# A change to a kernel

A Trainium2 kernel in raw Bass. Each change is traced through the code before it is run; then its result is given, and at the end why.

## The inputs

From the reference program:

~~~python
D_MODEL = 1024
BATCH = 1
SEQ = 256
DEPTH = 2
HEAD_DIM = 64
A_HEADS = 8
A_KV_HEADS = 2
A_WIDTH = A_HEADS * HEAD_DIM
A_KV_WIDTH = A_KV_HEADS * HEAD_DIM
IDX_HEADS = 4
IDX_DIM = 64
IDX_SCALE = (IDX_HEADS * IDX_DIM) ** -0.5
TOPK_MAX = 256
POOL_WINDOWS = (2, 4, 8, 16)
POOL_GROUP = 128
POOL_WIDTH = POOL_GROUP * len(POOL_WINDOWS)
EVEN_MIX_WIDTH = A_WIDTH + POOL_WIDTH
EVEN_IN_COLS = A_WIDTH + 2 * A_KV_WIDTH + IDX_HEADS * IDX_DIM + IDX_DIM + IDX_HEADS + POOL_WIDTH
C_HEADS = 16
C_WIDTH = C_HEADS * HEAD_DIM
D_FF = -(-8 * D_MODEL // (3 * 256)) * 256
N_EVEN = (DEPTH + 1) // 2
N_ODD = DEPTH // 2
Q_BLOCK = 128
EPS = 1e-6
DEPTH_2 = 1
RET_HEADS = 4
RET_DK = 128
RET_DV = 256
RET_CHUNK = 128
ROPE_BASE = 10000.0
MOBA_HEADS = 8
MOBA_DH = 64
MOBA_BLOCK = 256
MOBA_TOPK = 3
MOBA_QBLOCK = 64
FFN_HIDDEN = ((8 * D_MODEL + 3 * 256 - 1) // (3 * 256)) * 256
RET_QK = RET_HEADS * RET_DK
RET_V = RET_HEADS * RET_DV
MOBA_W = MOBA_HEADS * MOBA_DH
RMS_EPS = 1e-6
def setup_inputs(seed=0):
    out = dict(first_inputs(seed))
    for name, value in second_inputs(seed + 1).items():
        if name != "x":
            out[name + "_2"] = value
    return out
def setup_inputs(seed=0):
    import zlib
    import numpy as np
    out = dict(_drawn_inputs(seed))
    spreads = {}
    factors = {'ev_q_norm_g': 5.926,
     'ev_k_norm_g': 5.84,
     'norm1_w_2': 6.104,
     'q_norm_w_2': 8.0,
     'k_norm_w_2': 8.0,
     'norm2_w_2': 5.477}
    for name, (base, spread) in spreads.items():
        noise = np.random.default_rng([zlib.crc32(name.encode()), seed]).standard_normal(out[name].shape)
        drawn = base * np.exp(spread * noise) if base else spread * noise
        out[name] = __import__('jax').numpy.asarray(drawn.astype(out[name].dtype))
    for name, factor in factors.items():
        out[name] = (out[name] * factor).astype(out[name].dtype)
    return out
~~~

## The kernel

This version passes the check below. Parts that the changes do not touch are left out, as marked.

~~~python
from contextlib import ExitStack
import concourse.bass as bass
from concourse import mybir
import numpy as np
F32 = mybir.dt.float32
F32R = mybir.dt.float32r
ALU = mybir.AluOpType
ACT = mybir.ActivationFunctionType
AX_X = mybir.AxisListType.X
P = 128
SEQ = 256
NT = SEQ // P
D = 1024
KD = D // P
HD = 64
FF = 2816
FC = 256
# ... lines 18 to 24 left out
RET_HEADS = 4
# ... lines 26 to 30 left out
UNIT = 2048
RING = 3
SETS = SET_A, SET_B, SET_C = (0, 1), (2, 3), (4, 5)
TALL_MID = (2, 3, 4, 5)
TALL_ENDS, TALL_SPLIT = (6, 7, 0, 1), (0, 1, 4, 5)
XT_BANKS = ((6, 7), (2, 3))
E_LB, M_LB = (0, 1), ((4, 5), (6, 7))
KW_BANK, KW_T_BANK = 4, 5
PT_BANK = 6
# ... lines 40 to 51 stand in the diff
            order += [("P", p, 7), ("U", p + 2, 0), ("P", p, 4), ("D", p + 1), ("U", p + 2, 1), ("D", p), ("D", p + 2)]
    return order
FFN_ORDER = ffn_order()
FFN_UNITS = len(FFN_ORDER)
FFN_AT = {name: i for i, name in enumerate(FFN_ORDER)}
DOWNS = [name[1] for name in FFN_ORDER if name[0] == "D"]
DOWN_SEQ = {c: i for i, c in enumerate(DOWNS)}
CONST_COLS = {}
# ... lines 60 to 65 left out
def constants():
    c = np.zeros((P, CONST_N), np.float32)
    def put(name, a):
        at, n = CONST_COLS[name]
        c[:, at:at + n] = np.asarray(a, np.float32).reshape(P, n)
# ... lines 71 to 78 left out
    src, dst = t[:, None], t[None, :]
    bands = []
    for w in (2, 4, 8, 16):
        full = np.where((dst >= src) & (dst - src < w), 1.0 / np.minimum(dst + 1, w), 0.0) - np.eye(SEQ)
# ... lines 83 to 86 left out
    for h in range(RET_HEADS):
        full = np.where(dst >= src, np.exp(np.maximum(dst - src, 0) * lg[h]), 0.0)
# ... lines 89 to 96 left out
def program(nc, x, norm_mix_g, norm_ffn_g, ev_w_in, ev_w_out, ev_q_norm_g, ev_k_norm_g, ev_pool_w,
# ... lines 98 to 103 left out
    def add_wide(w, c0, n=512):
        at = len(units)
        units.extend([wide_src(w, c0, n, 0), wide_src(w, c0, n, 4)])
        return at
    def add_tall(w, pairs):
        at = len(units)
# ... lines 110 to 112 left out
    def add_ffn():
        at = len(units)
# ... lines 115 to 123 left out
    U_FFN = [add_ffn()]
# ... lines 125 to 138 left out
    FFN_W = [(ffn_w1[0], ffn_w3[0], ffn_w2[0]), (ffn_w1[1], ffn_w3[1], ffn_w2[1]),
# ... lines 140 to 142 left out
    FFN_NORM = (1, 3, 6)
    with ExitStack() as ctx:
        def sb(name, shape, dt=F32):
            return ctx.enter_context(nc.sbuf_tensor(name, shape, dt))
        def sem(name):
            return ctx.enter_context(nc.semaphore(name))
# ... lines 149 to 153 left out
        xh = sb("xh", [P, KD, SEQ], F32R)
        xl = sb("xl", [P, KD, SEQ], F32R)
        mh = sb("mh", [P, KD, SEQ], F32R)
        ml = sb("ml", [P, KD, SEQ], F32R)
        gains = sb("gains", [P, D])
# ... lines 159 to 167 left out
        psum = ctx.enter_context(nc.psum_tensor("psum", [P, 8, 512], F32))
        def const(name):
            at, n = CONST_COLS[name]
            return cst[:, at:at + n]
# ... lines 172 to 200 left out
        class Carve:
            def __init__(self, at=0):
                self.at = at
            def __call__(self, n):
                self.at += n
                assert self.at <= 14 * 1024, self.at
                return arena[:, self.at - n:self.at]
        def blocks(ap, n):
            return ap.rearrange("p (t n) -> p t n", t=n)
        take = Carve()
        f_silu, f_hidden = blocks(take(NT * FC), NT), blocks(take(NT * FC), NT)
        X11, X12, X22, X21, XT1, XT2 = (take(UNIT) for _ in range(6))
# ... lines 213 to 220 stand in the diff
        SOFTMAX_END = take.at
        e_sq = blocks(take(NT * 512), NT)
        e_kk = blocks(take(NT * P), NT)
        e_kw = take(SEQ)[0:KI_COLS, :]
# ... lines 225 to 251 left out
        gate_a = blocks(take(NT * D), NT)
# ... lines 253 to 255 left out
        gate_b = blocks(take(NT * D), NT)
        r_qT = gate_b[:, 0, :].rearrange("p (j t) -> p j t", j=4)
        r_kT = gate_b[:, 1, :].rearrange("p (j t) -> p j t", j=4)
        r_v = blocks(take(NT * D), NT)
        r_gate = blocks(take(NT * D), NT)
# ... lines 261 to 275 left out
        high_ready, low_ready, unit_used = sem("high_ready"), sem("low_ready"), sem("unit_used")
# ... lines 277 to 280 left out
        xn_ready, xT_ready, xh_ready, xl_ready = sem("xn_ready"), sem("xT_ready"), sem("xh_ready"), sem("xl_ready")
        x_added = sem("x_added")
        wide_ready = [sem("wide_ready_a"), sem("wide_ready_b"), sem("wide_ready_c")]
        tall_part = sem("tall_part")
        silu_ready, hidden_ready = sem("silu_ready"), sem("hidden_ready")
        hiddenT_ready, gh_ready, gl_ready = sem("hiddenT_ready"), sem("gh_ready"), sem("gl_ready")
# ... lines 287 to 292 stand in the diff
        c12_ready, c22_ready, c21_ready = sem("c12_ready"), sem("c22_ready"), sem("c21_ready")
        pair_silu, pair_hidden = sem("pair_silu"), sem("pair_hidden")
        headT_ready, headT_copied = sem("headT_ready"), sem("headT_copied")
        kw_copied, kw_ready = sem("kw_copied"), sem("kw_ready")
# ... lines 297 to 319 left out
        def bank(b, c0=0, c1=512):
            return psum[:, b, c0:c1]
# ... lines 322 to 329 left out
        def nth(k, t, q):
            return 4 * k + (t + 2 * q if k == 0 else 2 * t + q) + 1
# ... lines 332 to 357 left out
        def step_done(eng, f, c, t):
            if t:
                eng.wait_ge(unit_used, U_FFN[f] + FFN_AT["U", c, 1] + 1)
# ... lines 361 to 363 left out
                eng.wait_ge(wide_ready[ss], before + ((len(PLAIN) - 1) * f + PLAIN.index(c) if c else f + 1))
        def step_set(c):
            return 0 if c else 2
        def plain_seq(f, c):
# ... lines 368 to 375 stand in the diff
            if c in PLAIN:
                return f_hidden[:, 0, :], f_hidden[:, 1, :]
            return (f_half, f_C21[:, 0:FC]) if c in PAIRS else (f_C12[:, 0:FC], f_C22[:, 0:FC])
        def landed_count(n):
# ... lines 380 to 401 left out
        def _(sp):
            def ring_slot_free(n):
                m = RING_AT[n]
                if m >= RING:
                    sp.wait_ge(low_ready, RING_UNITS[m - RING] + 1)
                return m % RING
            def load(n):
                r = ring_slot_free(n)
                for k0, cols, src in units[n]:
                    rows = src.shape[0] // P
                    dst = raw[:, r, k0 * cols:(k0 + rows) * cols].rearrange("p (k c) -> p k c", k=rows)
                    done = first_half_in[HALVED.index(n)] if n in HALVED and k0 == 0 else landed[r]
                    sp.dma_start(dst, src.rearrange("(k p) c -> p k c", p=P)).then_inc(done, 16)
            def up_quarter(f, dst, c, second, done):
                dst = dst.rearrange("p (k c) -> p k c", k=4)
                for j in range(2):
                    src = FFN_W[f][j][second * 4 * P:(second + 1) * 4 * P, c * FC:(c + 1) * FC]
                    sp.dma_start(dst[:, :, j * FC:(j + 1) * FC], src.rearrange("(k p) c -> p k c", p=P)).then_inc(done, 16)
            def load_up(f, c, second):
                r = ring_slot_free(U_FFN[f] + FFN_AT["U", c, second])
                up_quarter(f, raw[:, r, :], c, second, landed[r])
            def load_down(f, c):
                r = ring_slot_free(U_FFN[f] + FFN_AT["D", c])
                for j in range(2):
                    sp.dma_start(raw[:, r, j * D:(j + 1) * D], FFN_W[f][2][c * FC + j * P:c * FC + (j + 1) * P, :]
                                 ).then_inc(landed[r], 16)
            def load_ffn(f):
                n0 = U_FFN[f]
                p = PAIRS[0]
# ... lines 431 to 434 left out
                sp.wait_ge(low_ready, ARENA_FREE[f])
                up_quarter(f, X11, p, 0, x11_in)
                up_quarter(f, X12, p + 1, 0, x12_in)
                load_down(f, 0)
                up_quarter(f, X22, p + 1, 1, x22_in)
                up_quarter(f, X21, p, 1, x21_in)
                load_down(f, 1)
                for p in PAIRS[:-1]:
                    def after_low(*unit):
                        sp.wait_ge(low_ready, n0 + FFN_AT[unit] + 1)
                    load_up(f, p + 2, 0)
                    after_low("P", p, 5)
                    up_quarter(f, X11, p + 3, 0, x11_in)
                    load_up(f, p + 2, 1)
# ... lines 449 to 458 stand in the diff
                load_up(f, p + 2, 0)
                load_down(f, p + 1)
                load_up(f, p + 2, 1)
                load_down(f, p)
# ... lines 463 to 493 left out
        def _(pool):
# ... lines 495 to 501 left out
            def row_rstd(k, e):
                for t in range(NT):
                    i = 2 * k + t
                    pool.wait_ge(sumsq_ready, 2 * e + t + 1)
                    nc.gpsimd.tensor_scalar(msq[:, i:i + 1], sumsq[:, i:i + 1], 1.0 / D, EPS,
                                            ALU.mult, ALU.add).then_inc(msq_ready, 1)
# ... lines 508 to 523 left out
            def split_low(n):
                pool.wait_ge(high_ready, n + 1)
                pool.wait_ge(low_ready, n)
                nc.gpsimd.tensor_tensor(low[:, n % RING, :], raw[:, n % RING, :], high[:, n % RING, :].bitcast(F32), ALU.subtract
                                        ).then_inc(low_ready, 1)
# ... lines 529 to 547 left out
            for t in range(NT):
                pool.wait_ge(gn_var_ready, t + 1)
                nc.gpsimd.tensor_scalar(gn_var[:, t, :], gn_mv[:, t, :, 1], 1.0, GN_EPS,
                                        ALU.mult, ALU.add).then_inc(gn_step, 1)
# ... lines 552 to 556 left out
        def _(act):
            def split_high(n):
# ... lines 559 to 565 left out
                nc.scalar.activation(high[:, n % RING, 0:cols], raw[:, r, 0:cols], ACT.Copy).then_inc(high_ready, 1)
            def block_high(n, src):
                act.wait_ge(unit_used, n - RING + 1)
                nc.scalar.activation(high[:, n % RING, :], src, ACT.Copy).then_inc(high_ready, 1)
            def split_high_halves(n):
# ... lines 571 to 574 left out
                nc.scalar.activation(high[:, r, 0:UNIT // 2], raw[:, r, 0:UNIT // 2], ACT.Copy).then_inc(first_half_high, 1)
                act.wait_ge(landed[r], 32 * (n // RING + 1) - 16)
                nc.scalar.activation(high[:, r, UNIT // 2:], raw[:, r, UNIT // 2:], ACT.Copy).then_inc(high_ready, 1)
            def x_high(k, e, dst=xh, amid={}):
                for t in range(NT):
                    for q in range(2):
                        if (t, q) in amid:
                            split_high(amid[t, q])
                        act.wait_ge(xT_ready, nth(k, t, q))
# ... lines 584 to 608 left out
            def headT_copy(event, dst, src, gain):
                act.wait_ge(headT_ready, event)
                nc.scalar.activation(dst, src, ACT.Copy, scale=gain).then_inc(headT_copied, 1)
# ... lines 612 to 625 left out
            def softmax_T(a, h):
# ... lines 627 to 630 left out
                nc.scalar.activation(probsT_of(a, j)[:, h % 2, :], bank(t_bank(a, j) + h % 2, 0, TRI), ACT.Copy
                                     ).then_inc(probsT_copied, 1)
            def softmax_out(a, j):
                act.wait_ge(pv_ready, 4 * a + j + 1)
                nc.scalar.activation(blocks(mh[:, j, :], NT), pv_out(a, j, slice(None)), ACT.Copy).then_inc(pv_high, 1)
# ... lines 636 to 641 left out
            def ffn(f):
                n0 = U_FFN[f]
                r0, r1 = x_rstd(FFN_NORM[f], 0), x_rstd(FFN_NORM[f], 1)
                def gated(c, t):
# ... lines 646 to 648 left out
                    nc.scalar.activation(f_silu[:, t, :], bank(SETS[step_set(c)][t], 0, FC), ACT.Silu,
                                         scale=x_rstd(FFN_NORM[f], t)).then_inc(silu_ready, 1)
                def hiddenT(c):
                    s = DOWN_SEQ[c]
                    act.wait_ge(hiddenT_ready, down_seq(f, c) + 1)
                    if s >= 2:
                        act.wait_ge(unit_used, n0 + FFN_AT["D", DOWNS[s - 2]] + 1)
                    nc.scalar.activation(gh[:, s % 2], bank(6).rearrange("p (k n) -> p k n", k=2), ACT.Copy).then_inc(gh_ready, 1)
                def up(c, second):
                    split_high(n0 + FFN_AT["U", c, second])
                def down(c):
                    split_high(n0 + FFN_AT["D", c])
                def pair_product_done(p, i):
                    act.wait_ge(unit_used, n0 + FFN_AT["P", p, i] + 1)
                def high_b11(p):
                    act.wait_ge(x11_in, 32 * pair_seq(f, p) + 32)
                    block_high(n0 + FFN_AT["P", p, 1], X11)
                def high_b21(p):
                    act.wait_ge(x21_in, 32 * pair_seq(f, p) + 32)
                    block_high(n0 + FFN_AT["P", p, 2], X21)
                def high_b22(p):
# ... lines 670 to 676 stand in the diff
                    pair_product_done(p, 2)
                    nc.scalar.activation(f_half, bank(0, 0, FC), ACT.Silu, scale=r0).then_inc(pair_silu, 1)
                def silu_of(p, c, ready):
                    act.wait_ge(ready, pair_seq(f, p) + 1)
                    nc.scalar.activation(c[:, 0:FC], c[:, 0:FC], ACT.Silu).then_inc(pair_silu, 1)
                def pair_begin(p):
                    w = downs_within(p)
                    if p > PAIRS[0]:
                        hiddenT(w[0])
# ... lines 686 to 701 stand in the diff
                    up(p + 2, 0)
                    silu_c11(p)
                    high_t(p, 7)
                    up(p + 2, 1)
                    silu_of(p, f_C12, c12_ready)
                    high_t(p, 4)
# ... lines 708 to 711 left out
                    down(p + 1)
                def last_pair_end(p):
                    high_t(p, 7)
                    silu_c11(p)
                    up(p + 2, 0)
                    high_t(p, 4)
                    silu_of(p, f_C12, c12_ready)
                    silu_of(p, f_C22, c22_ready)
                    down(p + 1)
                    hiddenT(p + 1)
                    up(p + 2, 1)
                    silu_of(p, f_C21, c21_ready)
                    down(p)
                    hiddenT(p)
                    gated(p + 2, 0)
# ... lines 727 to 742 stand in the diff
                    pair_end(p)
                pair_begin(PAIRS[-1])
                last_pair_end(PAIRS[-1])
                split_high(n0 + FFN_UNITS)
                split_high(n0 + FFN_UNITS + 1)
            act.dma_start(gains[P - 1:P, :], NORM_G[0].rearrange("(o n) -> o n", o=1)).then_inc(first_gain_in, 16)
            act.dma_start(ident, consts[:, 0:P]).then_inc(ident_in, 16)
            for t, q in FIRST_ORDER:
                if q:
                    split_high(t)
                act.wait_ge(xT_ready, nth(0, t, q))
                nc.scalar.activation(xh[:, 4 * q:4 * q + 4, t * P:(t + 1) * P],
                                     bank(XT_BANKS[t][q]).rearrange("p (k n) -> p k n", k=4), ACT.Copy).then_inc(xh_ready, 1)
            split_high_halves(U_KVQI)
            act.wait_ge(unit_used, U_KI + 2)
            nc.scalar.activation(e_kw, psum[0:KI_COLS, KW_BANK, 0:SEQ], ACT.Copy).then_inc(kw_copied, 1)
            split_high_halves(U_KVQI + 1)
            act.wait_ge(ident_in, 16)
            nc.scalar.activation(identr[:], ident, ACT.Copy).then_inc(masks_ready, 1)
# ... lines 762 to 765 left out
            for t in range(NT):
                act.wait_ge(kw_ready, 1)
                kw = bank(KW_T_BANK, t * P, t * P + KI_COLS)
                nc.scalar.activation(e_kk[:, t, :].rearrange("p (r d) -> p r d", r=2),
                                     kw[:, 0:HD].unsqueeze(1).to_broadcast([P, 2, HD]), ACT.Copy, scale=x_rstd(0, t)
                                     ).then_inc(ki_copied, 1)
                nc.scalar.activation(idx_w[:, t, :], kw[:, HD:KI_COLS], ACT.Copy, scale=x_rstd(0, t)
# ... lines 773 to 775 left out
            for t in range(NT):
                nc.scalar.activation(e_vqi[:, t, :], bank(SET_A[t], P, 512), ACT.Copy, scale=x_rstd(0, t)).then_inc(vqi_copied, 1)
# ... lines 778 to 789 left out
            nc.scalar.activation(e_pm.rearrange("p (b j) n -> p b (j n)", b=2), psum[:, 4:6, :], ACT.Copy).then_inc(pooled_copied, 1)
# ... lines 791 to 795 left out
            nc.scalar.activation(mh[:, 4:8, :].rearrange("p (b j) n -> p b (j n)", b=2), psum[:, 6:8, :], ACT.Copy
# ... lines 797 to 836 left out
            def stick_aT(p):
# ... lines 838 to 840 left out
                nc.scalar.activation(o_aT[:, p % A_RING], psum[:, A_T_BANK:A_T_BANK + 2, 0:TRI], ACT.Copy).then_inc(aT_copied, 1)
# ... lines 842 to 875 left out
            U = U_P2[0]
# ... lines 877 to 920 left out
            for t in range(NT):
                for q in range(2):
                    act.wait_ge(retT_ready, 2 * t + q + 1)
                    nc.scalar.activation(xh[:, 4 * q:4 * q + 4, t * P:(t + 1) * P],
                                         bank(2 + 2 * t + q).rearrange("p (k n) -> p k n", k=4), ACT.Copy).then_inc(ret_high, 1)
# ... lines 926 to 936 left out
        def _(dve):
            def split_low(n):
# ... lines 939 to 942 left out
                nc.vector.tensor_tensor(low[:, n % RING, 0:cols], raw[:, RING_AT[n] % RING, 0:cols],
                                        high[:, n % RING, 0:cols].bitcast(F32), ALU.subtract).then_inc(low_ready, 1)
            def block_low(n, src):
                dve.wait_ge(high_ready, n + 1)
                nc.vector.tensor_tensor(low[:, n % RING, :], src, high[:, n % RING, :].bitcast(F32), ALU.subtract
                                        ).then_inc(low_ready, 1)
            def split_low_halves(n):
                i, r = HALVED.index(n), n % RING
                dve.wait_ge(first_half_high, i + 1)
                nc.vector.tensor_tensor(low[:, r, 0:UNIT // 2], raw[:, r, 0:UNIT // 2], high[:, r, 0:UNIT // 2].bitcast(F32),
                                        ALU.subtract).then_inc(first_half_low, 1)
                dve.wait_ge(high_ready, n + 1)
                nc.vector.tensor_tensor(low[:, r, UNIT // 2:], raw[:, r, UNIT // 2:], high[:, r, UNIT // 2:].bitcast(F32),
                                        ALU.subtract).then_inc(low_ready, 1)
            def half(h):
                return slice(h * 512, (h + 1) * 512)
            def x_low(k, t, q, hi=xh, lo=xl):
                dve.wait_ge(xh_ready, nth(k, t, q))
                s = (slice(None), slice(4 * q, 4 * q + 4), slice(t * P, (t + 1) * P))
                nc.vector.tensor_tensor(lo[s], bank(XT_BANKS[t][q]).rearrange("p (k n) -> p k n", k=4),
                                        hi[s].bitcast(F32), ALU.subtract).then_inc(xl_ready, 1)
# ... lines 964 to 981 left out
            def residual(unit, end, banks):
                def add(t, h):
# ... lines 984 to 998 left out
            def head_sums(events, heads):
                for e in events:
                    dve.wait_ge(head_sq, e + 1)
                    sq = (e_sq if e < 4 else m_sq)[:, e % 2, 0:heads * HD]
                    nc.vector.tensor_reduce(head_ss[:, e, 0:heads], sq.rearrange("p (h d) -> p h d", h=heads),
                                            AX_X, ALU.add).then_inc(head_sum, 1)
                    dve.wait_ge(head_sum, e + 1)
                    nc.vector.tensor_scalar(head_ms[:, e, 0:heads], head_ss[:, e, 0:heads], 1.0 / HD, EPS,
                                            ALU.mult, ALU.add).then_inc(head_ms_ready, 1)
            def head_scale(e, src, dst, heads, k):
                dve.wait_ge(head_rs_ready, e + 1)
                return nc.vector.scalar_tensor_tensor(out=dst, in0=src, scalar=x_rstd(k, e % 2), in1=heads, op0=ALU.mult, op1=ALU.mult)
            def softmax_max(a, h, lb):
# ... lines 1012 to 1015 left out
                if a:
                    if h >= 4:
                        dve.wait_ge(probsT_ready, 8 + h - 3)
                    for t, (c0, c1) in enumerate(((0, P), (P, TRI))):
                        nc.vector.tensor_tensor_reduce(probs_of(a, h // 2)[:, b, c0:c1], bank(lb[b], c0, c1), causal[:, c0:c1],
                                                       -1.0, -MASKED, ALU.add, ALU.min, row_max[:, b, t:t + 1]
# ... lines 1022 to 1034 left out
            def softmax_out(a, j):
                dve.wait_ge(pv_high, 4 * a + j + 1)
                nc.vector.tensor_tensor(blocks(ml[:, j, :], NT), pv_out(a, j, slice(None)), blocks(mh[:, j, :].bitcast(F32), NT),
                                        ALU.subtract).then_inc(pv_low, 1)
# ... lines 1039 to 1044 left out
            def ffn(f):
                n0 = U_FFN[f]
                r0, r1 = x_rstd(FFN_NORM[f], 0), x_rstd(FFN_NORM[f], 1)
                def gated(c, t):
# ... lines 1049 to 1051 left out
                    nc.vector.scalar_tensor_tensor(out=f_hidden[:, t, :], in0=bank(SETS[step_set(c)][t], FC, 2 * FC),
                                                   scalar=x_rstd(FFN_NORM[f], t), in1=f_silu[:, t, :],
                                                   op0=ALU.mult, op1=ALU.mult).then_inc(hidden_ready, 1)
                def hiddenT(c):
                    b = DOWN_SEQ[c] % 2
                    dve.wait_ge(gh_ready, down_seq(f, c) + 1)
                    nc.vector.tensor_tensor(gl[:, b], bank(6).rearrange("p (k n) -> p k n", k=2), gh[:, b].bitcast(F32),
                                            ALU.subtract).then_inc(gl_ready, 1)
                def up(c, second):
                    split_low(n0 + FFN_AT["U", c, second])
# ... lines 1062 to 1068 stand in the diff
                def t1(p):
                    dve.wait_ge(x11_in, 32 * pair_seq(f, p) + 32)
                    dve.wait_ge(x12_in, 32 * pair_seq(f, p) + 32)
                    nc.vector.tensor_tensor(XT1, X12, X11, ALU.subtract).then_inc(t_ready, 1)
# ... lines 1073 to 1100 stand in the diff
                    nc.vector.tensor_tensor(f_C12, bank(7), f_s1, ALU.add).then_inc(u2_ready, 1)
                def c12(p):
                    pair_product_done(p, 3)
                    dve.wait_ge(u2_ready, pair_seq(f, p) + 1)
                    nc.vector.tensor_tensor(f_C12, bank(1), f_C12, ALU.add).then_inc(c12_ready, 1)
                def u3_and_c22(p):
                    pair_product_done(p, 7)
                    nc.vector.tensor_tensor(f_C21, bank(7), f_s1, ALU.add).then_inc(u3_ready, 1)
                    dve.wait_ge(u3_ready, pair_seq(f, p) + 1)
                    dve.wait_ge(s5_ready, pair_seq(f, p) + 1)
                    nc.vector.tensor_tensor(f_C22, f_C21, f_C22, ALU.add).then_inc(c22_ready, 1)
                def c21(p):
                    pair_product_done(p, 4)
                    nc.vector.scalar_tensor_tensor(out=f_C21, in0=bank(7), scalar=r1, in1=f_C21, op0=ALU.mult, op1=ALU.add
                                                   ).then_inc(c21_ready, 1)
                def gate_c11(p):
                    dve.wait_ge(pair_silu, 4 * pair_seq(f, p) + 1)
                    nc.vector.scalar_tensor_tensor(out=f_half, in0=bank(0, FC, 2 * FC), scalar=r0, in1=f_half,
                                                   op0=ALU.mult, op1=ALU.mult).then_inc(pair_hidden, 1)
                def gate_of(p, c, nth_silu):
                    dve.wait_ge(pair_silu, 4 * pair_seq(f, p) + nth_silu)
                    nc.vector.tensor_tensor(c[:, 0:FC], c[:, FC:], c[:, 0:FC], ALU.mult).then_inc(pair_hidden, 1)
                def pair_begin(p):
                    w = downs_within(p)
                    if p > PAIRS[0]:
                        hiddenT(w[0])
# ... lines 1127 to 1149 stand in the diff
                    gate_of(p, f_C12, 2)
                    t1(p + 3)
                    low_of(p, 4)
                    u3_and_c22(p)
                    low_of(p + 3, 1)
                    gate_of(p, f_C22, 3)
                    gated(p + 2, 0)
# ... lines 1157 to 1164 stand in the diff
                    gate_c11(p)
                    up(p + 2, 0)
                    c12(p)
                    gate_of(p, f_C12, 2)
                    u3_and_c22(p)
                    low_of(p, 4)
                    gate_of(p, f_C22, 3)
                    down(p + 1)
                    hiddenT(p + 1)
                    up(p + 2, 1)
                    c21(p)
                    gate_of(p, f_C21, 4)
                    hiddenT(p)
                    down(p)
                    gated(p + 2, 0)
# ... lines 1180 to 1204 stand in the diff
                pair_begin(PAIRS[-1])
                last_pair_end(PAIRS[-1])
                split_low(n0 + FFN_UNITS)
                return residual(n0, n0 + FFN_UNITS, TALL_MID)
# ... lines 1209 to 1244 left out
            def topk(t):
                k = (t + 1) * P
                return slice(t * P, t * P + k), causal[:, t * P:t * P + k], e_score[:, 0:k]
            def topk_scores(t):
                cols, mask, score = topk(t)
                dve.wait_ge(rel_ready, t + 1)
                for h in range(IDX_HEADS):
                    step(nc.vector.scalar_tensor_tensor(out=score, in0=e_rel[:, t, h, 0:(t + 1) * P], scalar=idx_w[:, t, h:h + 1],
                                                        in1=score if h else mask, op0=ALU.mult, op1=ALU.add))
# ... lines 1254 to 1282 left out
            dve.wait_ge(low_ready, U_EOUT + 1)
# ... lines 1284 to 1299 left out
            add = ffn(0)
# ... lines 1301 to 1338 left out
            add = ffn(1)
# ... lines 1340 to 1343 left out
            U = U_P2[0]
            for j in range(2 * len(U_P2)):
# ... lines 1346 to 1352 left out
                if last and c in (3, 4):
# ... lines 1354 to 1356 left out
                    for t in range(NT):
                        chunk_done(dve, unit, t)
                        src = bank(SETS[s][t]).rearrange("p (h x d) -> p h x d", h=RET_HEADS, x=2)
# ... lines 1360 to 1370 left out
                        nc.vector.tensor_tensor(r_tok[:, t, c - 3, :], r_tok[:, t, c - 3, :], r_half[:, t, :], ALU.add).then_inc(roped, 1)
# ... lines 1372 to 1406 left out
            for t in range(NT):
                for q in range(2):
                    dve.wait_ge(ret_high, 2 * t + q + 1)
                    s = (slice(None), slice(4 * q, 4 * q + 4), slice(t * P, (t + 1) * P))
                    nc.vector.tensor_tensor(xl[s], bank(2 + 2 * t + q).rearrange("p (k n) -> p k n", k=4),
                                            xh[s].bitcast(F32), ALU.subtract).then_inc(ret_low, 1)
# ... lines 1413 to 1437 left out
            add = ffn(2)
# ... lines 1439 to 1442 left out
        def _(pe):
# ... lines 1444 to 1448 left out
            def wait_x(k, t, q):
                pe.wait_ge(xl_ready, nth(k, t, q))
            def wide_unit(n, second, banks, cols, done, xk=None, mid=None, free=(), bank_free=None):
# ... lines 1452 to 1454 left out
                else:
                    pe.wait_ge(low_ready, n + 1)
                for t in range(NT):
# ... lines 1458 to 1463 left out
                    for k in range(4):
                        kk = 4 * second + k
                        if halved and t == 0 and k == 2:
                            pe.wait_ge(low_ready, n + 1)
# ... lines 1468 to 1484 left out
            def tall_unit(n, sh, sl, k0, banks, start, stop, mid=None, xk=None, late=None):
                pe.wait_ge(low_ready, n + 1)
                order = [(k, h) for h in range(2) for k in range(2)] if stop else [(k, h) for k in range(2) for h in range(2)]
# ... lines 1488 to 1505 left out
            def xT(k, parts):
                for t, q in parts:
                    pe.wait_ge(xn_ready, nth(k, t, q))
                    transposes(XT_BANKS[t][q], [xn[:, t, (4 * q + j) * P:(4 * q + j + 1) * P] for j in range(4)], xT_ready)
            XT_LATE, XT_BEFORE, XT_MID = ((0, 0), (0, 1)), ((1, 0),), ((1, 1),)
            def softmax_logits(lb, qT, kT, masked):
                for t, (c0, c1) in ((1, (P, TRI)), (0, (0, P))):
                    for e in range(2):
                        rows = slice(e * HD, (e + 1) * HD)
# ... lines 1515 to 1528 left out
            def softmax_pv(a, j, v):
                pe.wait_ge(probsT_copied, 8 * a + 2 * j + 2)
                for q, b, i in ((0, 0, 0), (1, 0, 1), (1, 1, 2)):
                    for e in range(2):
                        dst = pv_out(a, j, slice(e * HD, (e + 1) * HD))[:, q, :]
# ... lines 1534 to 1536 left out
            def ffn(f, xk, late=None):
                n0 = U_FFN[f]
                def hiddenT(c):
                    if c in PLAIN:
                        pe.wait_ge(hidden_ready, 2 * plain_seq(f, c) + 2)
                    elif c in PAIRS:
                        pe.wait_ge(pair_hidden, 4 * pair_seq(f, c) + 4)
                    else:
                        pe.wait_ge(pair_hidden, 4 * pair_seq(f, c - 1) + 3)
                    if down_seq(f, c):
                        pe.wait_ge(gl_ready, down_seq(f, c))
                    rows = hidden_of(c)
                    transposes(6, [rows[t][:, k * P:(k + 1) * P] for k in range(2) for t in range(NT)], hiddenT_ready)
                def down(c, mid=None, late=None):
                    s = DOWN_SEQ[c]
                    pe.wait_ge(gl_ready, down_seq(f, c) + 1)
                    tall_unit(n0 + FFN_AT["D", c], gh[:, s % 2], gl[:, s % 2], 0, TALL_MID, s == 0, s == FSTEPS - 1, mid, late=late)
                def product(p, i, out, tile, start, stop):
                    n = n0 + FFN_AT["P", p, i]
                    pe.wait_ge(low_ready, n + 1)
                    for k in range(4):
                        ins = three_products(out, n, k, 512, *tile(k), 0, 512, start and k == 0, stop and k == 3)
                    ins.then_inc(unit_used, 1)
                def x_tile(t, q):
                    def tile(k):
                        s = (slice(None), 4 * q + k, slice(t * P, (t + 1) * P))
# ... lines 1563 to 1574 stand in the diff
                    ins.then_inc(rbc_ready, 1)
                def up_after_pair(p):
                    g = pair_seq(f, p)
                    wide_unit(n0 + FFN_AT["U", p + 2, 0], 0, SET_A, 512, wide_ready[0],
                              bank_free=((pair_hidden, 4 * g + 1), (c12_ready, g + 1)))
                def pair_begin(p):
                    g = pair_seq(f, p)
# ... lines 1582 to 1597 stand in the diff
                    pe.wait_ge(s5_ready, g + 1)
                    product(p, 3, bank(1), sum_tile(4), False, True)
                def product_7(p):
                    pe.wait_ge(u2_ready, pair_seq(f, p) + 1)
                    product(p, 7, bank(7), sum_tile(3), False, True)
                def product_4(p):
                    pe.wait_ge(u3_ready, pair_seq(f, p) + 1)
                    product(p, 4, bank(7), x_tile(1, 1), True, True)
                def pair_end(p):
                    up_after_pair(p)
                    product_7(p)
                    wide_unit(n0 + FFN_AT["U", p + 2, 1], 1, SET_A, 512, wide_ready[0])
                    product_4(p)
                    hiddenT(p + 1)
                def last_pair_end(p):
                    product_7(p)
                    up_after_pair(p)
                    hiddenT(p + 1)
                    product_4(p)
                    down(p + 1)
                    hiddenT(p)
                    wide_unit(n0 + FFN_AT["U", p + 2, 1], 1, SET_A, 512, wide_ready[0])
                    down(p, mid=lambda: hiddenT(p + 2))
                    down(p + 2, late=late)
                xT(xk, XT_BEFORE)
                wide_unit(n0, 0, SET_C, 512, wide_ready[2], xk=xk, mid=lambda: xT(xk, XT_MID))
                wide_unit(n0 + 1, 1, SET_C, 512, wide_ready[2], xk=xk)
                x_row_scales()
# ... lines 1626 to 1631 stand in the diff
                pair_begin(PAIRS[-1])
                last_pair_end(PAIRS[-1])
            pe.wait_ge(first_gain_in, 16)
            pe.wait_ge(ones_ready, 1)
# ... lines 1636 to 1641 left out
            def index_unit(second):
                n = U_KI + second
                pe.wait_ge(low_ready, n + 1)
                wait_x(0, 1, second)
                dst = psum[0:KI_COLS, KW_BANK, 0:SEQ]
                for k in range(4):
                    kk = 4 * second + k
                    wh, wl = slot_tile(high, n, k, KI_COLS), slot_tile(low, n, k, KI_COLS)
                    nc.tensor.matmul(dst, wh, xh[:, kk, :], start=kk == 0, stop=False, skip_group_check=True)
                    nc.tensor.matmul(dst, wl, xh[:, kk, :], start=False, stop=False, skip_group_check=True)
                    ins = nc.tensor.matmul(dst, wh, xl[:, kk, :], start=False, stop=kk == KD - 1, skip_group_check=True)
# ... lines 1653 to 1669 left out
            def index_scores():
                pe.wait_ge(kiT_copied, 1)
                pe.wait_ge(qiT_copied, 1)
                for t in range(NT):
                    k = (t + 1) * P
                    for h in range(IDX_HEADS):
                        rows = slice((h % 2) * HD, (h % 2 + 1) * HD)
# ... lines 1677 to 1726 left out
            pe.wait_ge(low_ready, E0 + 1)
# ... lines 1728 to 1736 left out
            pe.wait_ge(low_ready, E1 + 1)
# ... lines 1738 to 1749 left out
            pe.wait_ge(low_ready, E2 + 1)
# ... lines 1751 to 1929 left out
~~~

## The check

Each version is built for the chip and then run in the instruction-level simulator with its race detector on. The run must end, and the outputs must be finite and agree with the reference within bounds. A version can fail by a data race, a semaphore race, a deadlock, NaN or inf, wrong values, a read of memory that it has not written, or a refusal by the build. The simulator fills memory that was never written with NaN and refuses most reads of bytes that still belong to an earlier tile. The race detector takes semaphore waits and drains, with what follows from them, as order. Queue order serves between TensorE's matmuls and transposes, except in the row-tile case below; on another engine it does not order a compute instruction's write after an earlier compute instruction's read, whatever the distance. It also counts as data races, when nothing orders them, two engines on one PSUM bank and 32-partition quadrant, reads included; two matmuls from different row tiles of one tiling mode into one bank and quadrant; and two Pool instructions in which different Q7 cores both read or both write the same 16 partitions, the cores being counted from each operand's start partition. A wait on an engine's compute instruction covers its earlier compute instructions. Most reads of SBUF or PSUM bytes last written under another tensor's name are refused, padding included.

## Change 1, to the kernel above

~~~diff
--- before.py
+++ after.py
@@ -40,12 +40,16 @@
 PAIRS = (2, 5, 8)
 PLAIN = (0, 1, 4, 7, 10)
 def downs_within(p):
-    return (0, 1) if p == PAIRS[0] else (p - 2, p - 1, p - 3)
+    return (p - 1,) if p == PAIRS[0] else (p - 2, p - 1, p - 3)
 def ffn_order():
-    order = [("U", 0, 0), ("U", 0, 1), ("U", 1, 0), ("U", 1, 1)]
+    order = [("U", 0, 0), ("U", 0, 1), ("U", 1, 0), ("U", 1, 1), ("D", 0)]
     for p in PAIRS:
         w = [("D", c) for c in downs_within(p)]
-        order += [("P", p, 1), w[0], ("P", p, 5), w[1], ("P", p, 6)] + w[2:] + [("P", p, 2), ("P", p, 3)]
+        if p == PAIRS[0]:
+            order += [("P", p, 1), ("P", p, 5), w[0], ("P", p, 6)]
+        else:
+            order += [("P", p, 1), w[0], ("P", p, 5), w[1], ("P", p, 6), w[2]]
+        order += [("P", p, 2), ("P", p, 3)]
         if p < PAIRS[-1]:
             order += [("U", p + 2, 0), ("P", p, 7), ("U", p + 2, 1), ("P", p, 4)]
         else:
@@ -213,8 +217,7 @@
         f_s1 = take(512)
         f_diag = blocks(take(NT * P), NT)
         f_ones = take(P)
-        f_x = XT1.rearrange("p (k n) -> p k n", k=KD)
-        f_sums = XT2.rearrange("p (s k n) -> p s k n", s=4, k=4)
+        f_x = XT2.rearrange("p (k n) -> p k n", k=KD)
         f_C12, f_C22, f_C21, f_half = xn[:, 0, 0:512], xn[:, 0, 512:1024], xn[:, 1, 0:512], xn[:, 1, 512:512 + FC]
         take = Carve()
         probs, probsT = blocks(take(2 * TRI), 2), blocks(take(2 * TRI), 2)
@@ -287,6 +290,7 @@
         head_sq, head_sum, head_ms_ready = sem("head_sq"), sem("head_sum"), sem("head_ms_ready")
         head_rs_ready, head_normed = sem("head_rs_ready"), sem("head_normed")
         x11_in, x12_in, x22_in, x21_in = sem("x11_in"), sem("x12_in"), sem("x22_in"), sem("x21_in")
+        x_copied = sem("x_copied")
         t_ready, prep_step, rbc_ready = sem("t_ready"), sem("prep_step"), sem("rbc_ready")
         sums_high, sums_low = sem("sums_high"), sem("sums_low")
         s1_ready, s5_ready, u2_ready, u3_ready = sem("s1_ready"), sem("s5_ready"), sem("u2_ready"), sem("u3_ready")
@@ -368,8 +372,6 @@
             return len(PLAIN) * f + PLAIN.index(c)
         def down_seq(f, c):
             return FSTEPS * f + DOWN_SEQ[c]
-        def t3_block(p):
-            return X12 if p == PAIRS[-1] else X22
         def pair_seq(f, p):
             return len(PAIRS) * f + PAIRS.index(p)
         def hidden_of(c):
@@ -449,10 +451,9 @@
                     load_down(f, p + 1)
                     after_low("P", p, 2)
                     up_quarter(f, X21, p + 3, 1, x21_in)
-                    after_low("U", p + 2, 0)
                     up_quarter(f, X12, p + 4, 0, x12_in)
                     load_down(f, p + 2)
-                    after_low("P", p, 7)
+                    after_low("P", p, 3)
                     up_quarter(f, X22, p + 4, 1, x22_in)
                     load_down(f, p)
                 p = PAIRS[-1]
@@ -670,7 +671,7 @@
                     act.wait_ge(x22_in, 32 * pair_seq(f, p) + 32)
                     block_high(n0 + FFN_AT["P", p, 3], X22)
                 def high_t(p, i):
-                    src, made = {5: (XT1, 1), 6: (XT2, 2), 4: (XT2, 3), 7: (t3_block(p), 4)}[i]
+                    src, made = {5: (XT1, 1), 6: (XT2, 2), 4: (XT2, 3), 7: (XT1, 4)}[i]
                     act.wait_ge(t_ready, 4 * pair_seq(f, p) + made)
                     block_high(n0 + FFN_AT["P", p, i], src)
                 def silu_c11(p):
@@ -686,16 +687,21 @@
                     high_t(p, 5)
                     pair_product_done(p, 1)
                     nc.scalar.activation(f_s1, bank(0), ACT.Copy, scale=r0).then_inc(s1_ready, 1)
-                    down(w[1])
                     if p > PAIRS[0]:
+                        down(w[1])
                         silu_of(p - 3, f_C21, c21_ready)
-                    hiddenT(w[1])
-                    high_t(p, 6)
+                        hiddenT(w[1])
+                        high_t(p, 6)
+                    else:
+                        hiddenT(w[0])
+                        down(w[0])
                     pair_product_done(p, 5)
                     nc.scalar.activation(f_C22, bank(1), ACT.Copy).then_inc(s5_ready, 1)
                     if p > PAIRS[0]:
                         down(w[2])
                         hiddenT(w[2])
+                    else:
+                        high_t(p, 6)
                     high_b21(p)
                     high_b22(p)
                 def pair_end(p):
@@ -727,16 +733,20 @@
                     down(p + 2)
                     gated(p + 2, 1)
                     hiddenT(p + 2)
+                for t in range(NT):
+                    for q in range(2):
+                        nc.scalar.activation(f_x[:, 4 * q:4 * q + 4, t * P:(t + 1) * P],
+                                             bank(XT_BANKS[t][q]).rearrange("p (k n) -> p k n", k=4), ACT.Copy).then_inc(x_copied, 1)
                 up(1, 1)
                 act.wait_ge(rstd_ready, 2 * NORMS.index(FFN_NORM[f]) + 2)
                 gated(0, 0)
                 gated(0, 1)
+                down(0)
+                hiddenT(0)
                 high_b11(PAIRS[0])
-                hiddenT(0)
-                act.wait_ge(prep_step, 9 * f + 9)
-                nc.scalar.activation(mh[:].rearrange("p k n -> p (k n)"), XT2, ACT.Copy).then_inc(sums_high, 1)
-                down(0)
                 gated(1, 0)
+                act.wait_ge(prep_step, 8 * f + 8)
+                nc.scalar.activation(mh[:], f_x, ACT.Copy).then_inc(sums_high, 1)
                 gated(1, 1)
                 for p in PAIRS[:-1]:
                     pair_begin(p)
@@ -1062,7 +1072,7 @@
                 def down(c):
                     split_low(n0 + FFN_AT["D", c])
                 def low_of(p, i):
-                    src = {1: X11, 2: X21, 3: X22, 4: XT2, 5: XT1, 6: XT2, 7: t3_block(p)}[i]
+                    src = {1: X11, 2: X21, 3: X22, 4: XT2, 5: XT1, 6: XT2, 7: XT1}[i]
                     block_low(n0 + FFN_AT["P", p, i], src)
                 def pair_product_done(p, i):
                     dve.wait_ge(unit_used, n0 + FFN_AT["P", p, i] + 1)
@@ -1073,28 +1083,29 @@
                 def t2(p):
                     dve.wait_ge(x22_in, 32 * pair_seq(f, p) + 32)
                     dve.wait_ge(t_ready, 4 * pair_seq(f, p) + 1)
+                    if p == PAIRS[0]:
+                        dve.wait_ge(sums_low, f + 1)
                     nc.vector.tensor_tensor(XT2, X22, XT1, ALU.subtract).then_inc(t_ready, 1)
                 def t4(p):
                     dve.wait_ge(x21_in, 32 * pair_seq(f, p) + 32)
                     dve.wait_ge(t_ready, 4 * pair_seq(f, p) + 2)
                     nc.vector.tensor_tensor(XT2, X21, XT2, ALU.subtract).then_inc(t_ready, 1)
                 def t3(p):
-                    nc.vector.tensor_tensor(t3_block(p), X22, X12, ALU.subtract).then_inc(t_ready, 1)
+                    nc.vector.tensor_tensor(XT1, X22, X12, ALU.subtract).then_inc(t_ready, 1)
                 def x_sums():
-                    at = 9 * f
+                    at = 8 * f
                     dve.wait_ge(rbc_ready, f + 1)
-                    dve.wait_ge(prep_step, at + 4)
+                    dve.wait_ge(x_copied, 4 * f + 4)
                     nc.vector.tensor_tensor(f_x, f_x, bank(7, 0, SEQ).unsqueeze(1).to_broadcast([P, KD, SEQ]), ALU.mult
                                             ).then_inc(prep_step, 1)
                     a11, a12, a21, a22 = (f_x[:, 4 * q:4 * q + 4, t * P:(t + 1) * P] for t in range(NT) for q in range(2))
-                    s1, s2, s3, s4 = (f_sums[:, i] for i in range(4))
+                    dve.wait_ge(prep_step, at + 4)
+                    nc.vector.tensor_tensor(a22, a21, a22, ALU.add).then_inc(prep_step, 1)
+                    nc.vector.tensor_tensor(a21, a11, a21, ALU.subtract).then_inc(prep_step, 1)
                     dve.wait_ge(prep_step, at + 5)
-                    nc.vector.tensor_tensor(s1, a21, a22, ALU.add).then_inc(prep_step, 1)
-                    nc.vector.tensor_tensor(s3, a11, a21, ALU.subtract).then_inc(prep_step, 1)
-                    dve.wait_ge(prep_step, at + 6)
-                    nc.vector.tensor_tensor(s2, s1, a11, ALU.subtract).then_inc(prep_step, 1)
-                    dve.wait_ge(prep_step, at + 8)
-                    nc.vector.tensor_tensor(s4, a12, s2, ALU.subtract).then_inc(prep_step, 1)
+                    nc.vector.tensor_tensor(a11, a22, a11, ALU.subtract).then_inc(prep_step, 1)
+                    dve.wait_ge(prep_step, at + 7)
+                    nc.vector.tensor_tensor(a12, a12, a11, ALU.subtract).then_inc(prep_step, 1)
                 def u2(p):
                     pair_product_done(p, 6)
                     dve.wait_ge(s1_ready, pair_seq(f, p) + 1)
@@ -1127,23 +1138,32 @@
                     low_of(p, 5)
                     if p > PAIRS[0]:
                         c21(p - 3)
-                    t2(p)
-                    down(w[1])
-                    hiddenT(w[1])
-                    if p > PAIRS[0]:
+                        t2(p)
+                        down(w[1])
+                        hiddenT(w[1])
                         gate_of(p - 3, f_C21, 4)
+                    else:
+                        hiddenT(w[0])
+                        t2(p)
+                        down(w[0])
                     low_of(p, 6)
                     t4(p)
                     if p > PAIRS[0]:
                         down(w[2])
                         hiddenT(w[2])
+                    t3(p)
+                    low_of(p, 2)
                 def pair_end(p):
-                    low_of(p, 2)
-                    u2(p)
-                    low_of(p, 3)
-                    t3(p)
-                    up(p + 2, 0)
-                    gate_c11(p)
+                    if p > PAIRS[0]:
+                        u2(p)
+                        low_of(p, 3)
+                        up(p + 2, 0)
+                        gate_c11(p)
+                    else:
+                        low_of(p, 3)
+                        up(p + 2, 0)
+                        gate_c11(p)
+                        u2(p)
                     c12(p)
                     low_of(p, 7)
                     up(p + 2, 1)
@@ -1157,8 +1177,6 @@
                     gated(p + 2, 1)
                     down(p + 1)
                 def last_pair_end(p):
-                    t3(p)
-                    low_of(p, 2)
                     u2(p)
                     low_of(p, 3)
                     low_of(p, 7)
@@ -1180,25 +1198,22 @@
                     gated(p + 2, 1)
                     down(p + 2)
                     hiddenT(p + 2)
-                up(1, 1)
                 dve.wait_ge(rstd_ready, 2 * NORMS.index(FFN_NORM[f]) + 2)
                 nc.vector.memset(f_ones, 1.0).then_inc(prep_step, 1)
                 for t in range(NT):
                     nc.vector.tensor_scalar(f_diag[:, t, :], ident, x_rstd(FFN_NORM[f], t), None, ALU.mult).then_inc(prep_step, 1)
-                dve.wait_ge(xl_ready, nth(FFN_NORM[f], 1, 1))
-                nc.vector.tensor_tensor(f_x, xh[:].bitcast(F32), xl[:].bitcast(F32), ALU.add).then_inc(prep_step, 1)
+                t1(PAIRS[0])
+                up(1, 1)
                 gated(0, 0)
                 gated(0, 1)
-                low_of(PAIRS[0], 1)
+                x_sums()
                 hiddenT(0)
-                x_sums()
                 down(0)
-                dve.wait_ge(sums_high, f + 1)
-                nc.vector.tensor_tensor(ml[:].rearrange("p k n -> p (k n)"), XT2, mh[:].bitcast(F32).rearrange("p k n -> p (k n)"),
-                                        ALU.subtract).then_inc(sums_low, 1)
-                t1(PAIRS[0])
                 gated(1, 0)
                 gated(1, 1)
+                low_of(PAIRS[0], 1)
+                dve.wait_ge(sums_high, f + 1)
+                nc.vector.tensor_tensor(ml[:], f_x, mh[:].bitcast(F32), ALU.subtract).then_inc(sums_low, 1)
                 for p in PAIRS[:-1]:
                     pair_begin(p)
                     pair_end(p)
@@ -1563,12 +1578,14 @@
                         return xh[s], xl[s]
                     return tile
                 def sum_tile(i):
+                    t, q = {1: (1, 1), 2: (0, 0), 3: (1, 0), 4: (0, 1)}[i]
                     def tile(k):
-                        s = (slice(None), 2 * (i - 1) + k // 2, slice(k % 2 * P, (k % 2 + 1) * P))
+                        s = (slice(None), 4 * q + k, slice(t * P, (t + 1) * P))
                         return mh[s], ml[s]
                     return tile
                 def x_row_scales():
-                    pe.wait_ge(prep_step, 9 * f + 3)
+                    pe.wait_ge(prep_step, 8 * f + 3)
+                    pe.wait_ge(x_copied, 4 * f + 4)
                     for t in range(NT):
                         ins = nc.tensor.matmul(bank(7, t * P, (t + 1) * P), f_ones, f_diag[:, t, :], start=True, stop=True,
                                                skip_group_check=True)
@@ -1582,16 +1599,20 @@
                     w = downs_within(p)
                     pe.wait_ge(hidden_ready, 2 * plain_seq(f, p - 1) + 1)
                     product(p, 1, bank(0), x_tile(0, 0), True, False)
-                    down(w[0])
-                    hiddenT(w[1])
-                    pe.wait_ge(sums_low, f + 1)
-                    product(p, 5, bank(1), sum_tile(1), True, False)
-                    down(w[1])
-                    if p > PAIRS[0]:
+                    if p == PAIRS[0]:
+                        hiddenT(w[0])
+                        pe.wait_ge(sums_low, f + 1)
+                        product(p, 5, bank(1), sum_tile(1), True, False)
+                        down(w[0])
+                        product(p, 6, bank(7), sum_tile(2), True, False)
+                    else:
+                        down(w[0])
+                        hiddenT(w[1])
+                        product(p, 5, bank(1), sum_tile(1), True, False)
+                        down(w[1])
                         hiddenT(w[2])
                         pe.wait_ge(c21_ready, g)
-                    product(p, 6, bank(7), sum_tile(2), True, False)
-                    if p > PAIRS[0]:
+                        product(p, 6, bank(7), sum_tile(2), True, False)
                         down(w[2])
                     pe.wait_ge(s1_ready, g + 1)
                     product(p, 2, bank(0), x_tile(0, 1), False, True)
@@ -1626,6 +1647,7 @@
                 wide_unit(n0 + 2, 0, SET_A, 512, wide_ready[0])
                 hiddenT(0)
                 wide_unit(n0 + 3, 1, SET_A, 512, wide_ready[0])
+                down(0)
                 for p in PAIRS[:-1]:
                     pair_begin(p)
                     pair_end(p)
~~~

### Trace

1. The diff, in order.
- Order lists: `("D", 0)` moves in front of the pairs. The first pair becomes P1, P5, D1, P6, P2, P3.
- `f_x` moves from `XT1` to `XT2`, and `f_sums` goes.
- Semaphore `x_copied` is new.
- `t3_block` goes, and T3 lives in `XT1`.
- SP: the X12 reload waits only for low P2, the X22 reload for low P3.
- ACT: T7 is taken from `XT1`, and the first pair is reordered. Four copies go from PSUM banks 6, 7, 2, 3 into `f_x`, and `mh` is filled from `f_x`.
- DVE: `x_sums` works in place, with 8 `prep_step` increments per FFN, `t2` gains a wait, t3 and low 2 move, and `ml` comes from `f_x`.
- PE: `sum_tile` indices, `x_row_scales` waits, first-pair order, and an early `down(0)`.

2. Does the high/low ring (3 slots) deadlock? Offsets from `n0` are U00=0, U01=1, U10=2, U11=3, D0=4, P1=5, P5=6, D1=7, P6=8, P2=9, P3=10, U(4,0)=11. ACT makes 3, 4, 5, 6, 7, 8, 9, 10, 11 in that order. DVE makes 3, 4, 5, 6, 7, 8, then `low_of(p, 2)`=9 and `low_of(p, 3)`=10. PE consumes P1, P5, `down(1)`=7, P6, P2, P3. D0 on ACT waits `unit_used` for two units used (4-3+1=2), and both are issued earlier on PE. The orders agree.

3. Does `hiddenT(0)` or `x_sums` close a cycle? PE issues `x_row_scales` after unit 1, waiting for prep 8f+3 and `x_copied` 4f+4. ACT's copies precede `up(1, 1)` and do not need the row scales. DVE's three preparation steps precede t1. t1 needs only the SP loads. ACT waits for prep 8f+8 after `gated(1, 0)`, and DVE runs `x_sums` before its own `gated(1, 0)`. `hiddenT(0)` has its ACT half ahead of that wait. No cycle.

4. `prep_step` per FFN: memset 1, two diagonals 3, multiply 4, a22 5, a21 6, a11 7, a12 8. `at = 8 * f` matches, and the waits at+4, at+5 and at+7 cover the written operands. a11 reads a22 (5), and a12 reads a11 (7).

5. The same steps, write after read: a21 is read by step 5 and written by step 6 with no wait between. a11 is read by step 6 and written by step 7 behind a wait for at+5 only. By the check's wording that is a write after an earlier read on a queue other than TensorE's. Against it, the version before the change does the like: `low_of(p, 6)` reads XT2 and `t4` then writes XT2 with waits for `x21_in` and t_ready +2 only. `t3` rewrote X22 straight after `low_of(p, 3)`. In every one of these the writing instruction also reads the same bytes in place. The place stays doubtful, and if it is counted it is also a data race.

6. Values: a22 becomes S1=a21+a22, a21 becomes S3=a11-a21, a11 becomes S2=S1-a11, a12 becomes S4=a12-S2. `sum_tile` maps 1 to (1,1)=a22, 2 to (0,0)=a11, 3 to (1,0)=a21, 4 to (0,1)=a12. Correct. The shapes of `f_x`, `mh` and `ml` are all [P, 8, 256].

7. T blocks: t3 writes XT1. Its readers are ACT high 5, which precedes low 5 through `high_ready`, then low 5 and t2. `t4` waits for t_ready +2, which is t2, and that wait covers low 5. Closed. High 7 waits for made=4, which is t3, the fourth. X12 is last read by t3, which stands before `low_of(p, 2)`. The SP wait on low P2 therefore covers it. X22 is last read by low 3, covered by the wait on P3.

8. t2 of the first pair overwrites `f_x`. It waits for `sums_low` f+1, which follows `sums_high`, so both readers are done.

9. PSUM for early `down(0)`, banks 2 to 5. Banks 4 and 5 hold step 0. `hiddenT(0)` waits for both `hidden_ready` counts. Banks 2 and 3 are read by the new ACT copies, and PE waits for `x_copied`. Bank 7 for the row scales is guarded by the same wait. P6 into bank 7 follows the `sums_low` wait, which covers the multiply that reads bank 7.

10. The new ACT copies are at the head of ffn, with no wait in the loop. Each reads `bank(XT_BANKS[t][q])`: 6, 7, 2, 3. Who else reads these banks? DVE's `x_low` does: `dve.wait_ge(xh_ready, nth(k, t, q))`, then a `tensor_tensor` reading the same bank over all 128 partitions, raising `xl_ready`. Does anything order ACT's second read after DVE's?

11. For (1, 1), bank 3: ACT's `x_high` raises `xh_ready`, which starts DVE's read of bank 3. ACT goes on to its f_x copies of banks 6, 7, 2, 3. For bank 6 some order may come through PE: unit 0 of FFN 0 waits for `xl_ready` 5 at t=0, and the (1, 1) transposes are its `mid`. For bank 3 nothing of the sort can exist before ACT's `x_high` of (1, 1).

12. Could a split in between help? ACT's units before the loop are at most `n0 + 2`, and `split_high` needs `unit_used` only up to n0 there, units of the previous phase. `up(1, 1)`, needing n0+1 (unit 0 done, thus x_low for (1, 0)), stands after the loop, and `rstd_ready` also comes after it. Landing of n0+2 depends on an older `low_ready`. The lines between `x_high` and `ffn` are left out, but no printed line gives ACT a wait on `xl_ready`. The removed DVE wait on `xl_ready` was DVE's own and did not serve ACT.

13. The Trainium skill's PSUM page says that ScalarE-read against VectorE-read on one bank and quadrant raises `PSUM_COLLISION`, disjoint columns included. The check counts reads too. Bank 3 in all four quadrants is therefore read by both engines, unordered. The `x_copied` waits protect only what follows the copies.

14. ACT's write into XT2 (columns 11264 to 13312 of 14336) follows the transposes of `xn`, which follow the residual. Earlier arena users should be finished, though their lines are left out.

15. Weighing: ring order, counts, values and reuse of X blocks close. The unguarded second read of banks 7, 2 and 3 by ACT beside DVE's `x_low` is met first, at the start of FFN 0. The in-place steps of `x_sums` come later and point to the same class. The forecast is a data race on a PSUM bank. The remaining doubt is a wait in the left-out ACT lines.

Verdict before the run: it fails with a data race (chance of passing: 27 in 100).

### Result

The version failed with a data race.

~~~text
PsumBankConflict: PSUM bank conflict (core 0): Activation READ(psum) and the earlier DVE READ(psum) both use PSUM bank 7, partitions 0-31, and nothing orders them: the earlier instruction is DVE instruction #137 and engine Activation is only synchronized with DVE instructions through #136.
Prior Instruction I-2250 : DVE TensorTensor wait:S[xh_ready]>=6 out=[dt.float32r@xl_set+1024:[[2048, 128], [256, 4], [1, 128]]] in=[dt.float32@psum_set+3584:[[4096, 128], [1, 512]], dt.float32@xh_set+1024:[[2048, 128], [256, 4], [1, 128]]] op=AluOpType.subtract  update:S[xl_ready]++1
Current Instruction I-831 : ACT Activation out=[dt.float32@arena_set+12288:[[14336, 128], [256, 4], [1, 128]]] in=[dt.float32@psum_set+3584:[[4096, 128], [1, 512]], 0, 1, 0] func=ActivationFunctionType.Copy  update:S[x_copied]++1
~~~

## Trying a fix

Steps 10 to 13 found this. The message's ACT copy reads bank 7 for `(0, 1)` and raises `x_copied`; DVE #137 is `x_low` at `xh_ready` 6, which is `nth(1, 0, 1)`. ACT needs `xl_ready`. Similarly, step 7 missed that `t1(p + 3)` overwrites `XT1` after `low_of(p, 7)` without a covering wait.

~~~diff
--- before.py
+++ after.py
@@ -736,4 +736,5 @@
                 for t in range(NT):
                     for q in range(2):
+                        act.wait_ge(xl_ready, nth(FFN_NORM[f], t, q))
                         nc.scalar.activation(f_x[:, 4 * q:4 * q + 4, t * P:(t + 1) * P],
                                              bank(XT_BANKS[t][q]).rearrange("p (k n) -> p k n", k=4), ACT.Copy).then_inc(x_copied, 1)
@@ -1080,4 +1081,6 @@
                     dve.wait_ge(x11_in, 32 * pair_seq(f, p) + 32)
                     dve.wait_ge(x12_in, 32 * pair_seq(f, p) + 32)
+                    if p > PAIRS[0]:
+                        dve.wait_ge(low_ready, n0 + FFN_AT["P", p - 3, 7] + 1)
                     nc.vector.tensor_tensor(XT1, X12, X11, ALU.subtract).then_inc(t_ready, 1)
                 def t2(p):
~~~

Each ACT copy now follows DVE's read of its bank. DVE likely issues every `x_low` of the norm before its ffn code, so no cycle should arise. The `low_ready` wait names an instruction already earlier in DVE's queue, so it cannot block forever. The main remaining risks are the early `t1(PAIRS[0])` against left-out SP lines, and the in-place writes of `x_sums`, though `t4` after `low_of(p, 6)` passed in the same form. Chance of passing: 77 in 100.

The patched version passed the check.

The run confirms that the patched version passes the check; it was not run on a chip. The patch cures the fault: each ACT copy waits for DVE's read of its tile. It gives up the overlap of that copy with that read and keeps the rest of the change. The `low_ready` hunk in `t1` was never run alone, so its need is argued from the code, not proven. That DVE issues every `x_low` before its ffn code rests on left-out lines.

## Why change 1 failed

The deciding rule is the check's own: two engines on one PSUM bank and 32-partition quadrant conflict, reads included. The Trainium skill's PSUM page agrees: ScalarE and VectorE reads that overlap there raise `PSUM_COLLISION` and mostly return wrong data. A chip is exposed whenever they overlap in time. Before the change DVE built `f_x` from `xh` and `xl`, so ACT made no second read.

For `t1`, the rule is that DVE's queue does not order a write after its own earlier read. Before the change T1's block `XT1` was not T3's, and `low_of(p, 7)` read another block. Now it reads `XT1`, and the `pair_silu` wait before `t1(p + 3)` does not reach that read. DVE's `split_low`, which `up(p + 2, 1)` calls between the two, has lines left out, so a covering wait there cannot be ruled out.

The trace in hindsight. Steps 10 to 13 decided it. Step 11 argued bank 3, while the message names bank 7, which step 15 included. Step 12 leaned on left-out ACT lines, and the message settles it for bank 7. Step 14 leaned on left-out lines too.

Step 7's "Closed" holds for the write by `t3`, but the step never tested the next write of `XT1`, by `t1(p + 3)`, against `low_of(p, 7)`. Step 15's list of what closes therefore claims too much if it is meant to take in `XT1`. No run showed a race there: the first fault stopped the first run, and the patched version has the added wait.

Step 5's doubt is settled for the check: the patched version keeps the same `x_sums` lines and was not refused.

To carry over. When a change makes an engine reread a PSUM bank that another engine also reads, check that waits order the two reads, whichever comes first, because read against read on one bank and quadrant is also a conflict.
